# A change to a kernel

A Trainium2 kernel in raw Bass. Each change is traced through the code before it is run; then its result is given, and at the end why.

## The inputs

From the reference program:

~~~python
D_MODEL = 1024
BATCH = 1
SEQ = 512
DEPTH = 1
EPS = 1e-6
NEG_INF = -1e30
A_HEADS = 8
A_HEAD_DIM = 64
A_WIDTH = A_HEADS * A_HEAD_DIM
DILATED_PATTERNS = ((128, 1), (512, 4), (2048, 16))
A_BLOCK = 64
REL_BUCKETS = 32
REL_MAX_DISTANCE = 1024
B_HEADS = 8
B_Q_LORA = 256
B_KV_LORA = 128
B_QK_NOPE = 64
B_QK_ROPE = 32
B_V_DIM = 64
B_WIDTH = B_HEADS * B_V_DIM
ROPE_THETA = 10000.0
B_Q_BLOCK = 128
MIX_WIDTH = A_WIDTH + B_WIDTH
IN_PROJ_WIDTH = 3 * A_WIDTH + B_Q_LORA + B_KV_LORA + B_QK_ROPE
N_GROUPS = 4
EXPERTS_PER_GROUP = 8
N_EXPERTS = N_GROUPS * EXPERTS_PER_GROUP
TOP_K_IN_GROUP = 2
EXPERT_FF = 256
MOE_BLOCK = 128
HG_HEADS = 8
HG_DK = 128
HG_DV = D_MODEL // HG_HEADS
HG_DIM_K = HG_HEADS * HG_DK
HG_DIM_V = HG_HEADS * HG_DV
RET_HEADS = 4
RET_DK = 256
RET_DV = 256
RET_DIM_K = RET_HEADS * RET_DK
RET_DIM_V = RET_HEADS * RET_DV
ROPE_BASE = 10000.0
MAX_POS_OFFSET = 4096
CHUNK = 64
N_EXPERTS_2 = N_GROUPS * EXPERTS_PER_GROUP
TOP_K = 2
D_EXPERT = 512
def setup_inputs(seed=0):
    out = dict(first_inputs(seed))
    for name, value in second_inputs(seed + 1).items():
        if name != "x":
            out[name + "_2"] = value
    return out
def setup_inputs(seed=0):
    import zlib
    import numpy as np
    out = dict(_drawn_inputs(seed))
    spreads = {}
    factors = {'b_router_group': 4.236, 'b_router_expert': 5.145, 'b_group_2': 3.414}
    for name, (base, spread) in spreads.items():
        noise = np.random.default_rng([zlib.crc32(name.encode()), seed]).standard_normal(out[name].shape)
        drawn = base * np.exp(spread * noise) if base else spread * noise
        out[name] = __import__('jax').numpy.asarray(drawn.astype(out[name].dtype))
    for name, factor in factors.items():
        out[name] = (out[name] * factor).astype(out[name].dtype)
    return out
~~~

## The kernel

This version passes the check below. Parts that the changes do not touch are left out, as marked.

~~~python
from contextlib import ExitStack
import itertools
import numpy as np
import concourse.bass as bass
from concourse import mybir
F32 = mybir.dt.float32
I32 = mybir.dt.int32
ALU = mybir.AluOpType
ACT = mybir.ActivationFunctionType
AX_X = mybir.AxisListType.X
P = 128
SEQ = 512
NT = SEQ // P
D = 1024
KD = D // P
# ... lines 16 to 24 left out
REL_BUCKETS, REL_MAX = 32, 1024
B_HEADS, Q_LORA, KV_LORA, NOPE, ROPE, V_DIM = 8, 256, 128, 64, 32, 64
C_WIDTH = Q_LORA + KV_LORA + ROPE
PAIRS = A_HEADS // 2
G_HEADS = 8
LEVELS = 7
# ... lines 31 to 33 left out
HG_ORDER = (0, 4, 1, 2, 3)
# ... lines 35 to 55 left out
class Count:
    def __init__(self, sem):
        self.sem, self.base, self.n = sem, 0, 0
    def up(self, k=1):
        self.n += k
        return self.sem, k
    def now(self):
        return self.sem, self.base + self.n
    def loop(self, i, per_turn):
        self.start, self.per_turn = self.base + self.n, per_turn
        self.base, self.n = i * per_turn + self.start, 0
    def loop_end(self, turns):
        assert self.n == self.per_turn, (self.n, self.per_turn)
        self.base, self.n = 0, self.start + turns * self.per_turn
def bucket_table():
    rel = (SEQ - 1) - np.arange(2 * SEQ)
    half, exact = REL_BUCKETS // 2, REL_BUCKETS // 4
# ... lines 73 to 80 left out
def rope_tables():
    half = ROPE // 2
# ... lines 83 to 124 left out
def build(nc, A, out):
    ctx = ExitStack()
    with ctx:
# ... lines 128 to 131 left out
        bank = [ctx.enter_context(nc.psum_tensor(f"bank{b}", [P, 512], F32)) for b in range(8)]
# ... lines 133 to 136 left out
        hT = sb("hT", [P, KD, SEQ])
        gains = sb("gains", [P, 3, KD])
        stat = sb("stat", [P, 64])
        stream = sb("stream", [P, 96 * 256])
        work = sb("work", [P, 19 * 1024])
# ... lines 142 to 195 left out
        relb = work[0:REL_BUCKETS + 1, 6 * SEQ:6 * SEQ + A_HEADS]
# ... lines 197 to 199 left out
        g_row = stream[:, 23552:24576]
# ... lines 201 to 205 left out
        masks = sb("masks", [P, LEVELS, P], mybir.dt.uint8)
        masks_wide = stream[:, 8192:8192 + LEVELS * P].bitcast(I32)
        head_row = sb("head_row", [P, 6, G_HEADS])
        oTh, at = cut(0, G_HEADS, SEQ)
# ... lines 210 to 216 left out
        Q, at = cut(at, SEQ)
        F, at = cut(at, 2, SEQ)
        sig, at = cut(at, SEQ)
        sqr, at = cut(at, SEQ)
        root, at = cut(at, SEQ)
        gate, at = cut(at, SEQ)
        V, at = cut(at, NT, P)
# ... lines 224 to 237 left out
        rattn, at = cut(at, NT, SEQ)
        cosr, sinr, ang, turns_ = (stream[:, 20480 + n * SEQ:20480 + (n + 1) * SEQ] for n in range(4))
# ... lines 240 to 246 stand in the diff
        ln_row = [stream[:, 20480:21504], stream[:, 21504:22528]]
        quarter = lambda a: a.rearrange("p (k n) -> p k n", k=4)
        hT_part = {(a, b): hT[:, 4 * a:4 * a + 4, b * 256:b * 256 + 256] for a in range(2) for b in range(2)}
        hT_sum = [quarter(stream[:, a:a + D]) for a in (8192, 9216, 10240, 22528)]
        w_sum = [[quarter(stream[:, a + n * SEQ:a + n * SEQ + SEQ]) for n in range(4)] for a in (0, 2048, 4096)]
# ... lines 252 to 257 stand in the diff
        rates = sb("rates", [P, 1])
        lb_in, h_copy = sem("lb_in"), sem("h_copy")
        hg_in = [sem(f"hg_in{c}") for c in range(5)]
        lb_ready = sem("lb_ready")
        (hp_done, h_sig, h_F, h_V, h_q, h_gate, h_init, l_done, h_upd, h_base, h_far, h_av, h_sq, h_nm, h_var,
         h_root, h_fin, h_keys) = (sem(n) for n in ("hp_done h_sig h_F h_V h_q h_gate h_init l_done h_upd h_base h_far h_av"
# ... lines 264 to 277 left out
        dve_own, act_own, pool_own = Count(sem("dve_own")), Count(sem("act_own")), Count(sem("pool_own"))
        fills_ready, table_mm, table_ready = sem("fills_ready"), sem("table_mm"), sem("table_ready")
        normed, tr_done, hT_ready = (sem(n) for n in ("normed", "tr_done", "hT_ready"))
        var_ready, root_ready = sem("var_ready"), sem("root_ready")
        proj_done, q_ready, k_ready, v_ready = (sem(n) for n in ("proj_done", "q_ready", "k_ready", "v_ready"))
# ... lines 283 to 286 left out
        c_done, c_ready, c_root, cn_ready, ct_done, ct_ready = (
            sem(n) for n in ("c_done", "c_ready", "c_root", "cn_ready", "ct_done", "ct_ready"))
# ... lines 289 to 306 left out
        def attention_pe(pe):
            def project(p, c, part=0, parts=1):
                if c == 0:
                    pe.wait_ge(w_pair_in[p % 2], 48 * (p // 2) + 48)
                if p and part == 0:
                    pe.wait_ge((q_ready, k_ready, v_ready)[c], p)
# ... lines 313 to 325 left out
                if part == parts - 1:
                    last.then_inc(proj_done, 1)
            def scores(p, i):
                n = p * NT + i
                if i == 0:
                    pe.wait_ge(q_ready, queries_ready(p))
                    pe.wait_ge(k_ready, p + 1)
# ... lines 333 to 349 left out
            def sums(p):
                pe.wait_ge(sums_ready, 2 * p + 1)
                pe.wait_ge(o_ready, p)
                pe.wait_ge(v_ready, min(p + 2, PAIRS))
                if p >= PAIRS - 1:
                    pe.wait_ge(k_ready, min(p + 3, 2 * PAIRS))
# ... lines 356 to 371 left out
            def values(p, i):
                n = p * NT + i
                if i == 0:
                    pe.wait_ge(out_copied, p)
                    if is_a(p):
                        pe.wait_ge(v_ready, p + 1)
                    else:
                        pe.wait_ge(vb_ready, NT)
                pe.wait_ge(pt_ready, 2 * n + 2)
                for j in range(2):
                    col = (p % PAIRS) * P + j * A_DIM
                    last = pe.matmul(bank[4][64 * j:64 * j + 64, :], (vA if is_a(p) else vB)[:, i, col:col + A_DIM],
                                     PT[:, j, i % 2, :], start=i == 0, stop=i == NT - 1)
                last.then_inc(av_done, 1)
# ... lines 386 to 703 left out
        def attention_act(act):
# ... lines 705 to 723 left out
            def values(p):
                act.wait_ge(proj_done, 3 * p + 3)
                act.activation(vA[:, :, p * P:(p + 1) * P], bank[5][:, :].rearrange("p (a b) -> p a b", a=NT),
                               ACT.Copy).then_inc(v_ready, 1)
# ... lines 728 to 734 left out
            def second_exp(p, i):
                n = p * NT + i
                for j in range(2):
                    to = PT[:, j, i % 2, :]
# ... lines 739 to 851 left out
        def fold_dve(dve, s, i, gain, banks=None):
            for h in range(2):
                dve.wait_ge(tr_done, (s * NT + i) * 2 + h + 1)
                src = bank[banks[h] if banks else 4 + (i % 2) * 2 + h][:, :].rearrange("p (a b) -> p a b", a=NT)
# ... lines 856 to 990 left out
            def step(ins):
                ins.then_inc(*dve_own.up())
                dve.wait_ge(*dve_own.now())
# ... lines 994 to 1080 left out
            def step(ins):
                ins.then_inc(*dve_own.up())
                dve.wait_ge(*dve_own.now())
# ... lines 1084 to 1268 left out
        def experts_pe(pe, m):
            def pair(i, b, slots, y_free, tokens):
# ... lines 1271 to 1282 left out
                if not y_free:
                    pe.wait_ge(*after(first_in, m.past * 3 + 2))
# ... lines 1285 to 1290 left out
            def further(i, q, b):
                pe.wait_ge(m.xg_in[1 - b], q * 16 + 16)
                pe.sem_inc(passed, 1)
# ... lines 1294 to 1298 left out
        def experts_act(act, m):
            def pair(i, y_free):
# ... lines 1301 to 1309 left out
                act.activation(m.y[:, 0, :], bank[4][:, :], ACT.Copy).then_inc(m.y_ready, 1)
            turns(lambda i, b: pair(i, i > 0))
            spare(act, blocks_needed(act, m), lambda i, q, b: pair(i, True))
        def tokens_dve(dve, m, i, b, first_bank=0):
            dve.wait_ge(m.xt_done, i + 1)
            for half in range(2):
                src = bank[first_bank + half][:, :].rearrange("p (k t) -> p k t", k=4)
# ... lines 1317 to 1323 left out
        def lists_dve(dve, m):
            def step(ins):
                ins.then_inc(*dve_own.up())
                dve.wait_ge(*dve_own.now())
            dve.wait_ge(*after(numbered, m.past * 3 + 3))
            step(dve.tensor_copy(m.entry, bank[7][:, 0:BLOCKS]))
            step(dve.tensor_scalar(m.second, m.entry, float(SEQ), -float(SEQ), ALU.is_ge, ALU.mult))
            for h in range(2):
                half = slice(h * 64, h * 64 + 64)
                dve.tensor_tensor(m.index_f[half, 0:PAIRS_ALL], m.entry[half, h::2], m.second[half, h::2],
                                  ALU.add).then_inc(*dve_own.up())
                step(dve.tensor_scalar(m.index_f[half, PAIRS_ALL:], m.entry[half, :], 2.0, float(h), ALU.mult, ALU.add))
            dve.tensor_copy(m.index_i, m.index_f).then_inc(first_in[0], 1)
        def experts_dve(dve, m, scale_rows=lambda: None):
            def pair(i, y_free, tokens):
# ... lines 1339 to 1346 left out
                dve.tensor_copy(m.hT, bank[6][:, 0:m.ff].rearrange("p (c t) -> p c t", c=m.fc)).then_inc(m.ht_ready, 1)
# ... lines 1348 to 1357 left out
            def body(i, b):
                pair(i, i > 0, (lambda: tokens_dve(dve, m, i + 1, 1 - b)) if i < PAIRS_MAIN - 1 else lambda: None)
            def further(i, q, b):
                tokens_dve(dve, m, i, 1 - b)
                pair(i, True, lambda: None)
# ... lines 1363 to 1369 left out
        def view(start, *dims):
            one = work[:, start:start + 1]
            return bass.AP(one.tensor, one.offset, [list(one.ap[0])] + [list(d) for d in dims])
# ... lines 1373 to 1376 left out
        def all_halves(start, b, step):
            return view(start, (SEQ, 2), (2 * b, SEQ // (2 * b)), (step, b))
# ... lines 1379 to 1385 stand in the diff
                n = KD // parts
                for k in range(part * n, part * n + n):
                    last = pe.matmul(bank[4 + c % 2][:, :], w_hg[:, c, k, :], hT[:, k, :], start=k == 0, stop=k == KD - 1)
            else:
# ... lines 1390 to 1399 stand in the diff
            hg_proj(pe, 0, 1, 0, 1)
            pe.wait_ge(h_q, 1)
            hg_proj(pe, 0, 2, 0, 1)
            pe.wait_ge(h_F, 1)
            hg_proj(pe, 0, 3, 0, 1)
            def head(h, more):
# ... lines 1406 to 1413 stand in the diff
                    last = pe.matmul(bank[0][:, i * P:(i + 1) * P], ksum[:, i * P:(i + 1) * P], Q[:, i * P:(i + 1) * P],
# ... lines 1415 to 1421 stand in the diff
                    b = 1 << (n - 1)
                    if n == 2:
                        pe.wait_ge(h_base, h + 1)
                    pe.wait_ge(h_keys, h * LEVELS + n)
                    for i in range(NT):
                        last = pe.matmul(bank[n % 2][:, i * P:(i + 1) * P], keys[:, i * P:(i + 1) * P], both_queries(b, i),
# ... lines 1428 to 1451 stand in the diff
                    last = pe.matmul(bank[0][:, m * P:(m + 1) * P], X[:, arrays[0], a * P:(a + 1) * P],
# ... lines 1453 to 1459 stand in the diff
                    last = pe.matmul(bank[1 + back][:, (a % 2) * 256:(a % 2 + 1) * 256], X[:, 3 * back, a * P:(a + 1) * P],
                                     X[:, 2 - back, (1 - back) * 256:(2 - back) * 256], start=True, stop=True)
                    if a % 2:
                        last.then_inc(l_done, 1)
                pe.wait_ge(h_copy, h * LEVELS + LEVELS)
                pe.wait_ge(h_far, h * 3 + 3)
                pe.wait_ge(h_V, h + 1)
                for a in range(NT):
# ... lines 1468 to 1474 stand in the diff
                head(h, True)
            head(G_HEADS - 1, False)
        def hg_act(act):
            act.wait_ge(lb_ready, 1)
            act.activation(head_row[:, 0, :], head_row[:, 4, :], ACT.Sigmoid).then_inc(lb_ready, 1)
# ... lines 1480 to 1505 stand in the diff
                    act.wait_ge(h_init, h + 1)
                else:
                    act.wait_ge(h_upd, h * 8 + n - 1)
                dst = keys.rearrange("p (m h b) -> p m h b", h=2, b=b)
# ... lines 1510 to 1525 stand in the diff
                    act.wait_ge(l_done, h * 11 + 10 + back)
                    act.activation(attnT[:, 2 * back:2 * back + 2, (1 - back) * 256:(2 - back) * 256],
                                   bank[1 + back][:, :].rearrange("p (a t) -> p a t", a=2), ACT.Copy).then_inc(h_far, 1)
# ... lines 1529 to 1542 stand in the diff
                dve.wait_ge(*dve_own.now())
            dve.wait_ge(lb_in, 80)
            step(dve.tensor_copy(cosr, sinr.bitcast(I32)))
# ... lines 1546 to 1549 left out
            for part in TWO_PI:
                step(dve.scalar_tensor_tensor(ang, turns_, -part, ang, ALU.mult, ALU.add))
# ... lines 1552 to 1554 left out
            step(dve.tensor_tensor(cosr, cosr, turns_, ALU.subtract))
            dve.tensor_scalar(cosr, cosr, PI_BELOW, -PI_BELOW, ALU.min, ALU.max).then_inc(ang_ready, 1)
        def rotate(dve, x, own, first, out, done, is_k):
            even, odd = bank[first], bank[first + 1]
            dve.wait_ge(rp_done, x * 7 + 2 + 2 * is_k)
            for o, (ce, co, op) in enumerate(((cosr, sinr, ALU.subtract), (sinr, cosr, ALU.add))):
# ... lines 1561 to 1568 left out
        def hg_dve(dve):
            dve.wait_ge(lb_in, 80)
            dve.tensor_tensor(head_row[:, 4, :], head_row[:, 5, :], head_row[:, 4, :], ALU.subtract).then_inc(lb_ready, 1)
# ... lines 1572 to 1583 stand in the diff
                dve.wait_ge(h_q, x + 1)
                dve.tensor_scalar(T, F, head_row[:, 1, bass.ds(x, 1)], head_row[:, 0, bass.ds(x, 1)], ALU.mult,
                                  ALU.add).then_inc(*own.up())
                dve.wait_ge(*own.now())
                dve.tensor_scalar(view(x_at, (3 * SEQ, 2), (1, SEQ)), T, -1.0, 1.0, ALU.mult, ALU.add).then_inc(*own.up())
                dve.tensor_tensor(X[:, 2, :], T[:, 0, :], Q, ALU.mult)
                dve.tensor_tensor(X[:, 1, :], T[:, 1, :], Q, ALU.mult)
# ... lines 1591 to 1599 stand in the diff
                    dve.wait_ge(l_done, h * 11 + n + 1)
                    if n >= 2:
# ... lines 1602 to 1607 left out
                    elif n <= LEVELS:
                        dve.wait_ge(h_copy, h * LEVELS + n - 1)
# ... lines 1610 to 1613 left out
                    if n <= LEVELS:
                        dve.copy_predicated(tiles_diag, masks[:, n - 1, :].unsqueeze(1).to_broadcast([P, NT, P]),
                                            four_tiles(bank[n % 2])).then_inc(h_copy, 1)
                        dve.wait_ge(h_upd, h * 8 + n)
# ... lines 1618 to 1628 stand in the diff
                    arrays(h + 1, own)
                else:
# ... lines 1631 to 1635 left out
                dve.tensor_tensor(sqr, bank[3][:, :], gate, ALU.mult).then_inc(*own.up())
                dve.wait_ge(h_root, h + 1)
                dve.reciprocal(root, root).then_inc(*own.up())
# ... lines 1639 to 1645 stand in the diff
            dve_own.loop_end(G_HEADS - 1)
            head(G_HEADS - 1, False, dve_own)
# ... lines 1648 to 1655 stand in the diff
                dve.wait_ge(*own.now())
            other = hT_part[b] if b else hT_sum[0 if n == 2 else 1]
            dve.tensor_tensor(hT_sum[(0, 2, 1, 3)[n]], hT_part[a], other, ALU.subtract).then_inc(*own.up())
        def weight_sums(dve, w, sums, own):
            dve.tensor_tensor(sums[2], w(0, 0), w(1, 0), ALU.subtract).then_inc(*own.up())
            dve.wait_ge(*own.now())
            dve.tensor_tensor(sums[0], w(1, 0), w(1, 1), ALU.add).then_inc(*own.up())
            dve.wait_ge(*own.now())
            dve.tensor_tensor(sums[1], sums[0], w(0, 0), ALU.subtract).then_inc(*own.up())
            dve.wait_ge(*own.now())
            dve.tensor_tensor(sums[3], w(0, 1), sums[1], ALU.subtract).then_inc(sums_of[0], 1)
# ... lines 1667 to 1670 left out
        def five_products(pe, w, sums, banks, t, third_free=None):
            one, two, three = (bank[b][:, 0:256] for b in banks)
            product(pe, one, w(0, 0), hT_part[0, 0])
            pe.wait_ge(*after(sums_of, t + 1))
            product(pe, two, sums[1], hT_sum[1])
            if third_free:
                pe.wait_ge(*third_free)
            product(pe, three, w(0, 1), hT_part[1, 0])
            pe.wait_ge(*after(part_copied, t + 1))
            product(pe, one, sums[0], hT_sum[0])
            pe.wait_ge(*after(part_added, t * 7 + 1))
            product(pe, two, sums[2], hT_sum[2])
        def two_products(pe, w, sums, banks, t):
            one, _, three = (bank[b][:, 0:256] for b in banks)
            pe.wait_ge(*after(part_added, t * 7 + 2))
            product(pe, three, w(1, 1), hT_sum[3])
            pe.wait_ge(*after(part_added, t * 7 + 3))
            product(pe, one, sums[3], hT_part[1, 1])
        def copy_first(act, banks, t, out):
            act.wait_ge(*after(part_done, t * 7 + 1))
            act.activation(out[:, 0, 0:256], bank[banks[0]][:, 0:256], ACT.Copy).then_inc(part_copied[0], 1)
        def add_parts(dve, banks, t, out, parts):
            blocks = [[out[:, o, h * 256:h * 256 + 256] for h in range(2)] for o in range(2)]
            (c00, c01), (c10, c11) = blocks
            done = (2, 3, 4, 5, 5, 6, 7)
            sums = ((halfway, c00, 1), (c00, c00, 2), (c01, halfway, 0), (c11, c01, 1), (c10, halfway, 1), (c10, c10, 2),
                    (c01, c01, 0))
            for n in parts:
                to, x, b = sums[n]
                dve.wait_ge(*after(part_done, t * 7 + done[n]))
                if n == 0:
                    dve.wait_ge(*after(part_copied, t + 1))
                dve.wait_ge(*after(part_added, t * 7 + n))
                dve.tensor_tensor(to, x, bank[banks[b]][:, 0:256], ALU.add).then_inc(part_added[0], 1)
        RET_BANKS = ((4, 5, 6), (7, 5, 6), (4, 5, 6))
# ... lines 1706 to 1710 left out
        def ret_proj(pe, x, n, part=0, parts=1):
# ... lines 1712 to 1725 left out
        def ret_pe(pe):
# ... lines 1727 to 1731 left out
            def values(x):
                pe.wait_ge(ret_in[3], x * 16 + 16)
                for i in range(NT):
                    if i == 0:
                        pe.wait_ge(*after(part_added, x * 21 - 1))
                    for k in range(KD):
                        last = pe.matmul(bank[6 + i // 2][:, (i % 2) * R_DIM:(i % 2 + 1) * R_DIM], hT[:, k, i * P:(i + 1) * P],
                                         w_ret[:, 3, k, :], start=k == 0, stop=k == KD - 1)
                last.then_inc(rp_done, 1)
            def head(h, more):
                x = h + 1
                first = lambda q, free=None: five_products(pe, ret_w(q), w_sum[q], RET_BANKS[q], h * 3 + q, free)
                second = lambda q: two_products(pe, ret_w(q), w_sum[q], RET_BANKS[q], h * 3 + q)
                if more:
                    pe.wait_ge(r_gate, x * 2)
                    pe.wait_ge(*after(part_added, h * 21))
# ... lines 1748 to 1755 left out
                if more:
                    second(0)
                    pe.wait_ge(ret_in[1], x * 16 + 16)
                    pe.wait_ge(*after(part_added, h * 21 + 6))
# ... lines 1760 to 1767 left out
                if more:
                    second(1)
                    pe.wait_ge(ret_in[2], x * 16 + 16)
                    pe.wait_ge(*after(part_added, h * 21 + 13))
# ... lines 1772 to 1782 left out
        def ret_act(act):
# ... lines 1784 to 1787 left out
            def values(x):
                act.wait_ge(rp_done, 7 + x)
                for v in range(2):
                    last = act.activation(rV[:, 2 * v:2 * v + 2, :], bank[6 + v][:, :].rearrange("p (a n) -> p a n", a=2), ACT.Copy)
                last.then_inc(r_V, 1)
# ... lines 1793 to 1817 left out
        def ret_dve(dve):
            dve.sem_inc(r_fin, 1)
            def gates(x, src):
                for v in range(2):
                    dve.wait_ge(r_sig, x * 2 + 1 + v)
                    dve.scalar_tensor_tensor(rgate[:, v, :], src(v), head_row[:, 3, bass.ds(x * 2 + v, 1)],
                                             rsq[:, v, :], ALU.mult, ALU.mult).then_inc(r_gate, 1)
            def sums(x, q, own):
# ... lines 1826 to 1900 left out
        def merge_pe(pe):
            pe.wait_ge(h_fin, G_HEADS)
            with pe.Fori(0, KD // 2) as i:
                for s in range(2):
                    pe.wait_ge(mrg_in[s], i * 64 + 64)
                    pe.wait_ge(m_ready, i * 2 + s + 1)
                    sums = [w_mrg[:, s, 1, 0:4, :]] + m_sum[s][1:]
# ... lines 1908 to 1931 left out
        def merge_dve(dve):
# ... lines 1933 to 1954 left out
            for i in range(NT):
                for n in (2 * i, 2 * i + 1):
                    dve.wait_ge(wo_done, 2 * NT + n + 1)
                    half = xres[:, i, (n % 2) * 512:(n % 2 + 1) * 512]
# ... lines 1959 to 2011 left out
        def _(sp):
# ... lines 2013 to 2053 left out
            sp.wait_ge(proj_done, 3)
# ... lines 2055 to 2057 left out
            sp.wait_ge(proj_done, 6)
# ... lines 2059 to 2092 left out
            def load_hg(h, c):
                sp.dma_start(w_hg[:, c, :, :], w_in2[:, :, bass.ds(h * P + HG_COLS[c], P)]).then_inc(hg_in[c], 16)
            def load_ret(h, c):
                sp.dma_start(w_ret[:, c, :, :], w_in2[:, :, bass.ds(h * R_DIM + R_COLS[c], R_DIM)]).then_inc(ret_in[c], 16)
            def load_decay(h):
                sp.dma_start(decay.unsqueeze(1), A["c_decay"][bass.ds(h, 1)].rearrange("a p n -> p a n")).then_inc(decay_in, 16)
            def load_merge(j, s):
                for c in range(2):
                    sp.dma_start(w_mrg[:, s, c, :, :], w_in2[:, :, bass.ds(j * P + M_COLS[c], P)]).then_inc(mrg_in[s], 16)
                for c, w in ((2, "w_branch_hg_2"), (3, "w_branch_ret_2")):
                    sp.dma_start(w_mrg[:, s, c, :, :], A[w].rearrange("(c p) n -> p c n", p=P)[:, :, bass.ds(j * P, P)]).then_inc(mrg_in[s], 16)
            col = lambda a: a.rearrange("a (h p) -> p (a h)", p=P)
            for r, g in ((2, "hg_norm_g_2"), (3, "ret_norm_g_2")):
                sp.dma_start(head_row[:, r, :], col(A[g]), allow_slow_non_contiguous=True).then_inc(lb_in, 16)
            sp.dma_start(head_row[:, 4:6, :].rearrange("p a h -> p (a h)"), col(A["hg_lb_logits_2"]),
# ... lines 2108 to 2111 left out
            for c in range(5):
                load_hg(0, c)
            sp.wait_ge(mixed, NT)
# ... lines 2115 to 2124 stand in the diff
            sp.dma_start(moe2.w_r[:, :, GROUPS:], A["w_router_2"].rearrange("(p k) n -> p k n", k=KD)).then_inc(r_in, 16)
            sp.dma_start(moe2.b_r, A["b_route_2"].partition_broadcast(P).rearrange("p a n -> p (a n)")).then_inc(r_in, 16)
# ... lines 2127 to 2129 left out
            sp.wait_ge(h_fin, G_HEADS)
# ... lines 2131 to 2136 left out
            with sp.Fori(0, R_HEADS - 2) as h:
                for c in range(3):
                    sp.wait_ge(*after(part_done, h * 21 + c * 7 + 7))
# ... lines 2140 to 2144 left out
            sp.wait_ge(*after(part_done, 7 * RET_PAIRS - 7))
            load_merge(0, 0)
            sp.wait_ge(*after(part_done, 7 * RET_PAIRS))
# ... lines 2148 to 2153 left out
            with sp.Fori(0, KD // 2 - 1) as i:
# ... lines 2155 to 2160 left out
            for i in range(NT):
                sp.wait_ge(*after(x_laid, i + 1))
# ... lines 2163 to 2167 left out
            for c, g in enumerate(("ln2_g_2", "ln2_b_2")):
# ... lines 2169 to 2176 left out
        def _(pe):
            pe.wait_ge(ident_in, 16)
            norm_pe(pe, 0, lambda i: xn[:, i % 2, :], xn_ready(0))
            pe.wait_ge(hT_ready, 2 * NT)
# ... lines 2181 to 2186 left out
            pe.wait_ge(hT_ready, 6 * NT)
# ... lines 2188 to 2194 left out
        @block.gpsimd
        def _(pool):
# ... lines 2197 to 2202 stand in the diff
        def _(act):
            act.wait_ge(fills_ready, 5)
            act.activation(rsum[:, 0, 0:1], ones[:, 0:1], ACT.Sqrt)
            for i in range(NT):
# ... lines 2207 to 2209 left out
                act.activation(stat[:, i:i + 1], stat[:, i:i + 1], ACT.Sqrt, scale=1.0 / D, bias=eps[:, 0:1]).then_inc(tile_root, 1)
# ... lines 2211 to 2214 left out
            for i in range(NT):
# ... lines 2216 to 2218 left out
                act.activation(stat[:, i:i + 1], stat[:, i:i + 1], ACT.Sqrt, scale=1.0 / D, bias=eps[:, 0:1]).then_inc(tile_root, 1)
# ... lines 2220 to 2225 left out
            for i in range(NT):
                root_tile_act(act, 5, i)
                act.wait_ge(ln_ready, i + 1)
                act.activation(moe2.x_wide[:, i], xres[:, i, :].rearrange("p (q k) -> p q k", k=KD), ACT.Copy).then_inc(x_laid[0], 1)
# ... lines 2230 to 2236 left out
        def _(dve):
# ... lines 2238 to 2264 left out
            for half in range(2):
                dve.wait_ge(table_mm, 1)
                dve.tensor_copy(table[:, half * SEQ:(half + 1) * SEQ], bank[half][0:A_HEADS, :]).then_inc(table_ready, 1)
                there = table_rev[:, (1 - half) * SEQ:(2 - half) * SEQ]
                dve.tensor_copy(bass.AP(there.tensor, there.offset + SEQ - 1, [list(there.ap[0]), [-1, SEQ]]),
                                bank[half][0:A_HEADS, :]).then_inc(table_ready, 1)
# ... lines 2271 to 2273 left out
            for i in range(NT):
                for n in (2 * i, 2 * i + 1):
                    dve.wait_ge(wo_done, n + 1)
                    half = xres[:, i, (n % 2) * 512:(n % 2 + 1) * 512]
                    dve.tensor_tensor(half, half, bank[out_bank[i][n % 2]][:, :], ALU.add).then_inc(x1_ready, 1)
# ... lines 2279 to 2296 left out
            for i in range(NT):
                dve.wait_ge(*after(result_in[i], 16))
# ... lines 2299 to 2302 left out
                dve.sem_inc(mixed, 1)
# ... lines 2304 to 2317 left out
            for i in range(NT):
                dve.wait_ge(*after(result_in[i], 32))
# ... lines 2320 to 2337 left out
    up = arrays.pop("w_q_up").reshape(Q_LORA, B_HEADS, NOPE + ROPE)
# ... lines 2339 to 2349 left out
~~~

## The check

Each version is built for the chip and then run in the instruction-level simulator with its race detector on. The run must end, and the outputs must be finite and agree with the reference within bounds. A version can fail by a data race, a semaphore race, a deadlock, NaN or inf, wrong values, a read of memory that it has not written, or a refusal by the build. The simulator fills memory that was never written with NaN and refuses most reads of bytes that still belong to an earlier tile. The race detector takes semaphore waits and drains, with what follows from them, as order. Queue order serves between TensorE's matmuls and transposes, except in the row-tile case below; on another engine it does not order a compute instruction's write after an earlier compute instruction's read, whatever the distance. It also counts as data races, when nothing orders them, two engines on one PSUM bank and 32-partition quadrant, reads included; two matmuls from different row tiles of one tiling mode into one bank and quadrant; and two Pool instructions in which different Q7 cores both read or both write the same 16 partitions, the cores being counted from each operand's start partition. A wait on an engine's compute instruction covers its earlier compute instructions. Most reads of SBUF or PSUM bytes last written under another tensor's name are refused, padding included.

## Change 1, to the kernel above

~~~diff
--- before.py
+++ after.py
@@ -240,7 +240,7 @@
         merged, at = cut(stage_at, KD, SEQ)
         msig, at = cut(at, 2, 2, SEQ)
         mtmp, at = cut(at, 2, 2, SEQ)
-        w_hg = stream[:, 6144:6144 + 5 * D].rearrange("p (c k n) -> p c k n", c=5, k=KD)
+        w_hg = stream[:, 0:5 * D].rearrange("p (c k n) -> p c k n", c=5, k=KD)
         w_ret = stream[:, 11264:11264 + 8 * D].rearrange("p (c k n) -> p c k n", c=4, k=KD)
         w_mrg = stream[:, 0:8 * D].rearrange("p (s c k n) -> p s c k n", s=2, c=4, k=KD)
         w_o2 = stream[:, 12288:12288 + 8 * D].rearrange("p (k n) -> p k n", k=KD)
@@ -252,6 +252,9 @@
         m_sum = [[None] + [quarter(stream[:, a:a + SEQ]) for a in (11264, 11776, 21504)],
                  [None] + [quarter(work[:, 16384 + a * SEQ:16384 + (a + 1) * SEQ]) for a in range(3)]]
         joint = [stream[:, a:a + D].rearrange("p (o n) -> p o n", o=2) for a in (6144, 7168)]
+        hg_sum = [[quarter(work[:, 4096 + pair * 2048 + n * SEQ:4096 + pair * 2048 + (n + 1) * SEQ]) for n in range(4)]
+                  for pair in range(2)]
+        hg_out = (F, joint[0])
         halfway = stream[:, 23552:23808]
         bn = sb("bn", [P, NT, 2, 6])
         mv = sb("mv", [P, NT, 2])
@@ -1379,7 +1382,7 @@
         tiles_diag = view(attn_at, (SEQ + P, NT), (1, P))
         pairs_off = view(attn_at + P, (2 * SEQ + 2 * P, 2), (SEQ - P, 2), (1, P))
         four_tiles = lambda b: b[:, :].rearrange("p (a t) -> p a t", a=NT)
-        def hg_proj(pe, x, c, part, parts):
+        def hg_proj(pe, x, c, part, parts, to=6):
             if part == 0:
                 pe.wait_ge(hg_in[c], x * 16 + 16)
             if c < 4:
@@ -1390,10 +1393,50 @@
                 n = NT // parts
                 for i in range(part * n, part * n + n):
                     for k in range(KD):
-                        last = pe.matmul(bank[6][:, i * P:(i + 1) * P], hT[:, k, i * P:(i + 1) * P], w_hg[:, c, k, :],
+                        last = pe.matmul(bank[to][:, i * P:(i + 1) * P], hT[:, k, i * P:(i + 1) * P], w_hg[:, c, k, :],
                                          start=k == 0, stop=k == KD - 1)
             if part == parts - 1:
                 last.then_inc(hp_done, 1)
+        def after(part, n):
+            return part[0], part[1] + n
+        HG_PAIRS = ((1, 2), (0, 3))
+        HG_ISSUE = ("A1", "A2", "A3", "A4", "A5", "B1", "B2", "A6", "A7", "B3", "B4", "B5", "B6", "B7")
+        HG_ADDS = ("A0", "A1", "A2", "A3", "A4", "A5", "B0", "A6", "B1", "B2", "B3", "B4", "B5", "B6")
+        HG_ADDS_AT = {1: ("A0",), 2: ("A1", "A2"), 3: ("A3", "A4"), 4: ("A5", "B0"), 5: ("A6", "B1", "B2"), 6: ("B3", "B4"),
+                      7: ("B5", "B6")}
+        HG_FILL = {0: ("A2",), 1: ("A3", "A4"), 2: ("A5", "B1"), 3: ("B2", "A6"), 4: ("A7", "B3"), 5: ("B4", "B5"), 6: ("B6", "B7")}
+        HG_BANKS = ((4, 5, 7), (6, 2, 3))
+        h_part, h_added, h_first, h_wsum, h_xsum = (proj_done, 3 * PAIRS), (q_ready, 3 * PAIRS), (k_ready, 2 * PAIRS), (v_ready, PAIRS), (c_done, NT)
+        def hg_w(pair):
+            return lambda n, half: w_hg[:, HG_PAIRS[pair][n], 4 * half:4 * half + 4, :]
+        def product_no(h, name):
+            return after(h_part, h * 14 + HG_ISSUE.index(name) + 1)
+        def added_no(h, name):
+            return after(h_added, h * 14 + 14 + HG_ADDS.index(name) + 1)
+        def hg_product(pe, h, name):
+            letter, n = name[0], int(name[1])
+            pair = "AB".index(letter)
+            w, sums = hg_w(pair), hg_sum[pair]
+            b, weight, x = ((0, lambda: w(0, 0), hT_part[0, 0]), (1, lambda: sums[1], hT_sum[1]), (2, lambda: w(0, 1), hT_part[1, 0]),
+                            (0, lambda: sums[0], hT_sum[0]), (1, lambda: sums[2], hT_sum[2]), (2, lambda: w(1, 1), hT_sum[3]),
+                            (0, lambda: sums[3], hT_part[1, 1]))[n - 1]
+            if n == 1:
+                pe.wait_ge(*added_no(h - 1, letter + "6"))
+                pe.wait_ge(h_V, h + 1)
+                if pair:
+                    pe.wait_ge(h_gate, h + 1)
+                for c in HG_PAIRS[pair]:
+                    pe.wait_ge(hg_in[c], h * 16 + 32)
+            elif n == 2:
+                pe.wait_ge(*after(h_xsum, 1))
+                pe.wait_ge(*after(h_wsum, h * 2 + pair + 1))
+            elif n == 4:
+                pe.wait_ge(*after(h_first, h * 2 + pair + 1))
+            elif n >= 5:
+                pe.wait_ge(*added_no(h, letter + str(n - 5)))
+            for k in range(4):
+                last = pe.matmul(bank[HG_BANKS[pair][b]][:, 0:256], weight()[:, k, :], x[:, k, :], start=k == 0, stop=k == 3)
+            last.then_inc(h_part[0], 1)
         def hg_pe(pe):
             hg_proj(pe, 0, 0, 0, 1)
             hg_proj(pe, 0, 4, 0, 1)
@@ -1406,8 +1449,10 @@
                 x = h + 1
                 pe.wait_ge(h_F, x * 2)
                 if more:
-                    hg_proj(pe, x, 0, 0, 2)
+                    hg_product(pe, h, "A1")
                 else:
+                    pe.wait_ge(*added_no(G_HEADS - 2, "B6"))
+                    pe.wait_ge(h_V, G_HEADS)
                     ret_proj(pe, 0, 0, 0, 2)
                 pe.wait_ge(h_init, h + 1)
                 for i in range(NT):
@@ -1415,7 +1460,8 @@
                                      start=True, stop=True)
                 last.then_inc(l_done, 1)
                 if more:
-                    hg_proj(pe, x, 0, 1, 2)
+                    for name in HG_FILL[0]:
+                        hg_product(pe, h, name)
                 else:
                     ret_proj(pe, 0, 0, 1, 2)
                 for n in range(1, LEVELS + 1):
@@ -1428,24 +1474,14 @@
                                          start=True, stop=True)
                     last.then_inc(l_done, 1)
                     if more:
-                        c, part = HG_ORDER[(n + 1) // 2], (n + 1) % 2
-                        if n == 1:
-                            pe.wait_ge(h_V, x)
-                        if n == 3:
-                            pe.wait_ge(h_gate, h + 1)
-                        if n == 5:
-                            pe.wait_ge(h_q, x + 1)
-                        if n == 7:
-                            pe.wait_ge(h_F, x * 2 + 1)
-                            hg_proj(pe, x, 3, 0, 4)
-                            hg_proj(pe, x, 3, 1, 4)
+                        if n < LEVELS:
+                            for name in HG_FILL[n]:
+                                hg_product(pe, h, name)
                         else:
-                            hg_proj(pe, x, c, part, 2)
+                            pe.wait_ge(*added_no(h, "A6"))
+                            hg_proj(pe, x, 4, 0, 4, 4)
+                            hg_proj(pe, x, 4, 1, 4, 4)
                     elif n < LEVELS:
-                        if n == 1:
-                            pe.wait_ge(h_gate, x)
-                        if n == 3:
-                            pe.wait_ge(h_V, x)
                         ret_proj(pe, 0, (n + 1) // 2, (n + 1) % 2, 2)
                 pe.wait_ge(h_upd, h * 8 + 7)
                 for m, (a, t, arrays) in enumerate(((0, 1, (0, 2)), (1, 0, (3, 1)), (2, 3, (0, 2)), (3, 2, (3, 1)))):
@@ -1453,7 +1489,7 @@
                                      X[:, arrays[1], t * P:(t + 1) * P], start=True, stop=True)
                 last.then_inc(l_done, 1)
                 if more:
-                    hg_proj(pe, x, 3, 2, 4)
+                    hg_proj(pe, x, 4, 2, 4, 4)
                 pe.wait_ge(h_upd, h * 8 + 8)
                 for a in range(NT):
                     back = a // 2
@@ -1468,7 +1504,7 @@
                     last = pe.matmul(bank[3][:, :], V[:, a, :], attnT[:, a, :], start=a == 0, stop=a == NT - 1)
                 last.then_inc(h_av, 1)
                 if more:
-                    hg_proj(pe, x, 3, 3, 4)
+                    hg_proj(pe, x, 4, 3, 4, 4)
                 pe.wait_ge(h_sq, h + 1)
                 pe.matmul(bank[2][:, :], ones[:, :], sqr, start=True, stop=True).then_inc(h_nm, 1)
             with pe.Fori(0, G_HEADS - 1) as h:
@@ -1480,26 +1516,25 @@
             act.wait_ge(ang_ready, 1)
             act.activation(sinr, sinr, ACT.Sin)
             act.activation(cosr, cosr, ACT.Sin).then_inc(rot_ready, 1)
-            def sig_q(x, first):
-                if not first:
-                    act.wait_ge(h_gate, x)
-                act.wait_ge(hp_done, x * 5 + 1)
-                act.activation(sig, bank[4][:, :], ACT.Sigmoid).then_inc(h_sig, 1)
-            def sig_f(x, c):
-                act.wait_ge(hp_done, x * 5 + 3 + c)
+            def sig_q(x, src):
+                act.activation(sig, src, ACT.Sigmoid).then_inc(h_sig, 1)
+            def sig_gate(x, src):
+                act.wait_ge(h_q, x + 1)
+                act.activation(sig, src, ACT.Sigmoid).then_inc(h_sig, 1)
+            def values(b):
+                act.activation(V, four_tiles(bank[b]), ACT.Copy).then_inc(h_V, 1)
+            act.wait_ge(hp_done, 1)
+            sig_q(0, bank[4][:, :])
+            act.wait_ge(hp_done, 2)
+            values(6)
+            for c in range(2):
+                act.wait_ge(hp_done, 3 + c)
                 act.activation(F[:, c, :], bank[5 - c][:, :], ACT.Sigmoid).then_inc(h_F, 1)
-            def sig_gate(x):
-                act.wait_ge(h_q, x + 1)
-                act.wait_ge(hp_done, x * 5 + 5)
-                act.activation(sig, bank[5][:, :], ACT.Sigmoid).then_inc(h_sig, 1)
-            def values(x):
-                act.wait_ge(hp_done, x * 5 + 2)
-                act.activation(V, four_tiles(bank[6]), ACT.Copy).then_inc(h_V, 1)
-            sig_q(0, True)
-            values(0)
-            sig_f(0, 0)
-            sig_f(0, 1)
-            sig_gate(0)
+            act.wait_ge(hp_done, 5)
+            sig_gate(0, bank[5][:, :])
+            def first_product(h, pair):
+                act.wait_ge(*product_no(h, "AB"[pair] + "1"))
+                act.activation(hg_out[pair][:, 0, 0:256], bank[HG_BANKS[pair][0]][:, 0:256], ACT.Copy).then_inc(h_first[0], 1)
             def level_keys(h, n):
                 b = 1 << (n - 1)
                 if n == 1:
@@ -1510,16 +1545,21 @@
                 act.activation(dst, both_keys(b), ACT.Copy).then_inc(h_keys, 1)
             def head(h, more):
                 level_keys(h, 1)
+                if more:
+                    first_product(h, 0)
                 act.wait_ge(l_done, h * 11 + 1)
                 act.activation(tiles_diag, four_tiles(bank[0]), ACT.Copy).then_inc(h_base, 1)
-                if more:
-                    sig_q(h + 1, False)
                 for n in range(2, LEVELS + 1):
                     level_keys(h, n)
-                    if more and n == 5:
-                        sig_f(h + 1, 0)
+                    if more and n == 4:
+                        first_product(h, 1)
+                    if more and n == 6:
+                        act.wait_ge(*added_no(h, "A6"))
+                        act.activation(F, F, ACT.Sigmoid).then_inc(h_F, 2)
                 if more:
-                    sig_f(h + 1, 1)
+                    act.wait_ge(h_gate, h + 1)
+                    act.wait_ge(*added_no(h, "B6"))
+                    sig_q(h + 1, joint[0][:, 0, :])
                 act.wait_ge(l_done, h * 11 + 9)
                 act.activation(pairs_off, bank[0][:, :].rearrange("p (a b t) -> p a b t", a=2, b=2), ACT.Copy).then_inc(h_far, 1)
                 for back in range(2):
@@ -1529,14 +1569,30 @@
                 act.wait_ge(h_av, h + 1)
                 act.activation(sqr, bank[3][:, :], ACT.Square).then_inc(h_sq, 1)
                 if more:
-                    values(h + 1)
+                    act.wait_ge(hp_done, h + 6)
+                    values(4)
                 act.wait_ge(h_var, h + 1)
                 act.activation(root, root, ACT.Sqrt).then_inc(h_root, 1)
                 if more:
-                    sig_gate(h + 1)
+                    sig_gate(h + 1, joint[0][:, 1, :])
             with act.Fori(0, G_HEADS - 1) as h:
                 head(h, True)
             head(G_HEADS - 1, False)
+        def hg_pool(pool):
+            def step(own, out, a, b, op):
+                pool.tensor_tensor(out, a, b, op).then_inc(*own.up())
+                pool.wait_ge(*own.now())
+            with pool.Fori(0, G_HEADS - 1) as h:
+                pool_own.loop(h, 6)
+                for pair in range(2):
+                    w, sums = hg_w(pair), hg_sum[pair]
+                    for c in HG_PAIRS[pair]:
+                        pool.wait_ge(hg_in[c], h * 16 + 32)
+                    step(pool_own, sums[0], w(1, 0), w(1, 1), ALU.add)
+                    step(pool_own, sums[1], sums[0], w(0, 0), ALU.subtract)
+                    step(pool_own, sums[2], w(0, 0), w(1, 0), ALU.subtract)
+                    pool.tensor_tensor(sums[3], w(0, 1), sums[1], ALU.subtract).then_inc(h_wsum[0], 1)
+            pool_own.loop_end(G_HEADS - 1)
         def angles_dve(dve):
             def step(ins):
                 ins.then_inc(*dve_own.up())
@@ -1572,12 +1628,24 @@
             dve.wait_ge(lb_ready, 2)
             dve.tensor_scalar(head_row[:, 1, :], head_row[:, 0, :], -1.0, 1.0, ALU.mult, ALU.add).then_inc(*dve_own.up())
             dve.wait_ge(*dve_own.now())
-            def query(x):
+            def query(x, src):
                 dve.wait_ge(h_sig, x * 2 + 1)
-                dve.tensor_tensor(Q, bank[4][:, :], sig, ALU.mult).then_inc(h_q, 1)
-            def gates(x):
+                dve.tensor_tensor(Q, src, sig, ALU.mult).then_inc(h_q, 1)
+            def add_products(h, names):
+                for name in names:
+                    pair, n = "AB".index(name[0]), int(name[1])
+                    (c00, c01), (c10, c11) = ([hg_out[pair][:, o, t * 256:t * 256 + 256] for t in range(2)] for o in range(2))
+                    to, x, b = ((halfway, c00, 1), (c00, c00, 2), (c01, halfway, 0), (c11, c01, 1), (c10, halfway, 1),
+                                (c10, c10, 2), (c01, c01, 0))[n]
+                    dve.wait_ge(*product_no(h, name[0] + str((2, 3, 4, 5, 5, 6, 7)[n])))
+                    if n == 0:
+                        dve.wait_ge(*after(h_first, h * 2 + pair + 1))
+                    sem_, count = added_no(h, name)
+                    dve.wait_ge(sem_, count - 1)
+                    dve.tensor_tensor(to, x, bank[HG_BANKS[pair][b]][:, 0:256], ALU.add).then_inc(h_added[0], 1)
+            def gates(x, src):
                 dve.wait_ge(h_sig, x * 2 + 2)
-                dve.scalar_tensor_tensor(gate, bank[5][:, :], head_row[:, 2, bass.ds(x, 1)], sig, ALU.mult,
+                dve.scalar_tensor_tensor(gate, src, head_row[:, 2, bass.ds(x, 1)], sig, ALU.mult,
                                          ALU.mult).then_inc(h_gate, 1)
             def arrays(x, own):
                 dve.wait_ge(h_F, x * 2 + 2)
@@ -1591,9 +1659,16 @@
                 dve.wait_ge(*own.now())
                 dve.tensor_tensor(ksum, X[:, 0, :], X[:, 3, :], ALU.add).then_inc(h_init, 1)
             angles_dve(dve)
-            query(0)
+            dve.wait_ge(hT_ready, 6 * NT)
+            for n in range(4):
+                hT_sums(dve, n, dve_own)
+            dve.wait_ge(*dve_own.now())
+            dve.sem_inc(h_xsum[0], 1)
+            query(0, bank[4][:, :])
             arrays(0, dve_own)
-            gates(0)
+            gates(0, bank[5][:, :])
+            dve.wait_ge(h_gate, 1)
+            dve.sem_inc(h_added[0], 14)
             def head(h, more, own):
                 for n in range(1, LEVELS + 2):
                     b = 1 << (n - 1)
@@ -1618,11 +1693,10 @@
                         starts = view(t_at, (SEQ, 2), (2 * b, SEQ // (2 * b)))
                         dve.tensor_tensor(starts, starts, view(t_at + b, (SEQ, 2), (2 * b, SEQ // (2 * b))),
                                           ALU.mult).then_inc(*own.up())
-                    if n == 3 and more:
-                        query(h + 1)
-                    if 2 <= n <= 5 and not more:
-                        dve.wait_ge(hp_done, 5 * G_HEADS)
-                        hT_sums(dve, n - 2, own)
+                    if more and n <= LEVELS:
+                        add_products(h, HG_ADDS_AT[n])
+                if more:
+                    query(h + 1, joint[0][:, 0, :])
                 dve.wait_ge(h_upd, h * 8 + 8)
                 dve.wait_ge(l_done, h * 11 + 11)
                 if more:
@@ -1639,7 +1713,7 @@
                 dve.wait_ge(*own.now())
                 dve.tensor_tensor(oTh[:, bass.ds(h, 1), :], sqr.unsqueeze(1), root.unsqueeze(1), ALU.mult).then_inc(h_fin, 1)
                 if more:
-                    gates(h + 1)
+                    gates(h + 1, joint[0][:, 1, :])
             with dve.Fori(0, G_HEADS - 1) as h:
                 dve_own.loop(h, 4 + LEVELS)
                 head(h, True, dve_own)
@@ -1648,8 +1722,6 @@
         part_done, part_copied, part_added, sums_of = (s_done, 64), (exp_done, 64), (biased, 64), (added, 32)
         numbered, first_in, x_laid = (table_mm, 1), (table_ready, 4), (c_root, 1)
         result_in = [(toep_in, 16 + 32 * PAIRS), (toep_rev_in, 16 + 32 * PAIRS), (latent_in, 112), (list_zero, 32)]
-        def after(part, n):
-            return part[0], part[1] + n
         def hT_sums(dve, n, own):
             a, b = (((0, 1), (0, 0)), ((1, 1), (0, 1)), ((1, 1), None), ((1, 0), None))[n]
             if n >= 2:
@@ -2115,10 +2187,16 @@
             sp.dma_start(sinr.bitcast(I32), A["positions_2"].partition_broadcast(P).rearrange("p a n -> p (a n)")).then_inc(lb_in, 16)
             for c in range(4):
                 load_ret(0, c)
-            with sp.Fori(0, G_HEADS - 1) as h:
-                for n, c in enumerate(HG_ORDER):
-                    sp.wait_ge(hp_done, h * 5 + n + 1)
-                    load_hg(h + 1, c)
+            for n, c in enumerate(HG_ORDER):
+                sp.wait_ge(hp_done, n + 1)
+                load_hg(1, c)
+            with sp.Fori(0, G_HEADS - 2) as h:
+                for pair, last in ((0, "A7"), (1, "B7")):
+                    sp.wait_ge(*product_no(h, last))
+                    for c in reversed(HG_PAIRS[pair]):
+                        load_hg(h + 2, c)
+                sp.wait_ge(hp_done, h + 6)
+                load_hg(h + 2, 4)
             sp.dma_start(moe2.before, A["c_before"]).then_inc(route_in, 16)
             sp.dma_start(moe2.route, A["c_route"]).then_inc(route_in, 16)
             sp.dma_start(moe2.w_r[:, :, 0:GROUPS], A["w_group_2"].rearrange("(p k) n -> p k n", k=KD)).then_inc(r_in, 16)
@@ -2197,6 +2275,7 @@
             squares_pool(pool)
             route_pool(pool, moe1)
             experts_pool(pool, moe1)
+            hg_pool(pool)
             route_pool(pool, moe2)
             experts_pool(pool, moe2)
         @block.scalar
~~~

### Trace

1. Hunks in order.
   - `w_hg` moves from `stream` 6144..11264 to 0..5120.
   - New `hg_sum` lies in `work` 4096..8192. `hg_out` is `F` and `joint[0]` (`stream` 6144..7168).
   - `hg_proj` gains `to`. `after` moves up. `hg_product` and its tables appear, with banks (4,5,7) and (6,2,3) and counts reused on `proj_done`, `q_ready`, `k_ready`, `v_ready`, `c_done`.
   - PE heads issue 14 seven-product steps, then the V projection into bank 4.
   - ACT copies first products and applies sigmoids from SBUF. The new `hg_pool` makes the weight sums.
   - DVE builds `hT_sums` at the start and runs 14 adds per head.
   - SP reloads weights on product counts. Pool calls `hg_pool` between the two expert phases.

2. Algebra. Pool makes s0=w10+w11, s1=s0-w00, s2=w00-w10, s3=w01-s1, as `weight_sums` does. The seven operand pairs match `five_products` and `two_products`, and the add tuple and the list (2,3,4,5,5,6,7) match `add_parts`. Pair 0 is columns 1 and 2, giving `F[:,0]` and `F[:,1]`; pair 1 is 0 and 3, giving query and gate. Values agree.

3. Do the weights survive until every reader is done? SP loads head 1 after `hp_done` 1..5, in the order 0,4,1,2,3 that PE projects. At h=0, `hg_product` and Pool wait `hg_in` at 32, which is that second load. In the Fori, h=0..5, SP waits for A7 or B7 before loading h+2 (up to 7). A7 follows A2 on PE, and A2 waited `h_wsum`, whose Pool instruction comes after the three other sums. Both readers are therefore covered. Column 4 waits `hp_done` h+6: five initial counts plus one per head gives exactly that.

4. Can Pool overwrite `hg_sum` while PE reads it? The next turn waits for the load that SP issues after A7 (or B7), so the chain is PE, SP, DMA, Pool. Within a turn each dependent sum waits `pool_own`: three steps per pair and six per turn, equal to `pool_own.loop(h, 6)`. The operands are SBUF `[P,4,128]`, legal for GpSimd.

5. Counts on `h_added`. `dve.sem_inc(h_added[0], 14)` follows `h_gate` 1. At h=0, A1 asks `added_no(-1,"A6")`, which is base-14+14+8 = base+8, and the first add asks base+14. Both hold. At h=3, A0 asks base+56, reached after three heads. At h=6, B6 ends at base+112, and the last head waits `added_no(6,"B6")`, the same number. The expression `h-1` is negative only in an intermediate.

6. Is there a cycle inside a head?
   - PE: A1, base, A2, level 1, A3 A4, level 2, A5 B1, level 3, B2 A6, level 4, A7 B3, level 5, B4 B5, level 6, B6 B7, level 7.
   - DVE at n=1 does A0 (needs A2). n=2 does A1 and A2 (A3, A4). n=3 does A3 and A4 (A5). n=4 does A5 and B0 (A6, B2, ACT copy).
   - n=5 does A6, B1, B2. B2 needs product B4, issued after level 5, which needs only the copy. n=6 needs B5; n=7 needs B6 and B7.
   - Going back, A5 needs A0 from n=1; A6 and A7 need A1 and A2 from n=2; B5 needs B0 from n=4; B6 and B7 need B1 and B2 from n=5. Each is earlier.
   - ACT waits A6 after key level 6, and level 7 keys follow; add A6 belongs to n=5. No cycle appears.

7. The head's end. DVE calls `query(h+1)` after n=8. It needs `sig_q`, which ACT issues after B6 and `h_gate` h+1. PE's far matmuls wait `h_upd` h*8+8, before query on DVE. ACT then waits `h_av` and `hp_done` h+6; PE's fourth V part follows `h_av` without waiting on `h_sq`. `sig_gate` follows `h_q`, and `gates` follows it. This completes.

8. PSUM reuse, the sharpest area.
   - Banks 2 and 3 carry B2 and B3. Before them DVE must have finished the previous head's variance and `bank[3]` times `gate`. B1 waits `h_gate` h+1, and `gates` follows those reads on DVE.
   - Later PE writes bank 2 for the far tiles and bank 3 for `h_av` after `h_upd` +8, which comes after adds B5 and B6 at n=7.
   - Bank 4: the V projection waits add A6, and the next A1 waits `h_V`.
   - Products 5, 6, 7 wait adds 0, 1, 2, which read the same bank; product 4 waits ACT's copy.
   - At h=0, bank 5's gate projection is read by ACT and DVE before the `sem_inc` of 14.
   - The Trainium skill's PSUM page makes any two engines on a bank and quadrant a collision; these waits keep them apart.

9. Last head: the removed `h_gate` and `h_V` waits guarded the old banks. The replacements, `added_no(G_HEADS - 2, "B6")` and `h_V` G_HEADS, cover all reads of banks 4 to 7. `ret_proj`'s own banks are left out.

10. SBUF overwrites on one engine.
   - `F`: the ACT copy follows `h_init`, hence DVE's read into `T`.
   - `joint[0]`: the ACT copy waits B1, which waited `h_gate` h+1, so `query` and `gates` have read it. ACT's own earlier sigmoid reads are ordered through `h_sig` and DVE.
   - `halfway`: B0 waits A5, after A4's read; the next A0 waits B6.
   - `sig`: `sig_q` waits `h_gate` h+1.
   - `Q`: rewritten after `l_done` +9, later than in the old n=3 position.
   All ordered.

11. `F` now gets `then_inc(h_F, 2)` once per head. PE waits 2x and DVE 2x+2, so the totals match. The Trainium skill's overview states that compute semaphores increment by 1. Is 2 refused? No printed check of the builder says so, and a larger step breaks no wait here, so only a small build risk remains.

12. `hT_sum` at 8192..11264 and 22528..23552 is written once, after `hT_ready` 6*NT, and no longer overlaps `w_hg`. `turns_` ends at 22528 and `halfway` begins at 23552. `masks_wide` also starts at 8192, but the old `w_hg` load overwrote it earlier still. `w_sum` shares 0..6144; the lines that write it for `ret` are left out, but DVE's retention phase follows PE counts beyond the last `w_hg` product.

13. Unseen places. `load_hg(0, c)` runs before `sp.wait_ge(mixed, NT)`, and what occupied `stream` 0..5120 until then is left out, as are SP's four lines just before. `work` 4096..8192 starts right after `oTh`, and its other names are left out. Any other wait on the smaller `hp_done` total is also unseen. No printed line shows a fault there.

14. Weighing: no race, cycle or wrong operand appears in the printed chain. The riskiest visible access is product B2 into bank 2, closed by `pe.wait_ge(h_gate, h + 1)` in B1 and by `h_upd` +8 at the other end. The largest remaining doubt is the early load into `stream` 0..5120, which would be a data race if earlier expert data were still in use. The forecast is a pass.

Verdict before the run: it passes the check (chance of passing: 68 in 100).

### Result

The version passed the check. It also gave the right result on a Trainium2 chip.

## Why change 1 passed

A near version failed with a data race:

~~~text
PsumBankConflict: PSUM bank conflict (core 0): DVE READ(bank4) and the earlier PE WRITE(bank4) both use PSUM bank 4, partitions 0-31, and nothing orders them: the earlier instruction is PE instruction #1684 and engine DVE is only synchronized with PE instructions through #1676.
Prior Instruction I-4359 :  PE Matmult out=[dt.float32@bank4_set+256:[[512, 128], [1, 256]]] in=[dt.float32@hT_set+1536:[[4096, 128], [1, 256]], dt.float32@stream_set+384:[[24576, 128], [1, 128]]] start_tensor_calc=False stop_tensor_calc=True tile_size=(128, 128) tile_position=(0, 0)  update:S[proj_done]++1
[cut]
~~~

From that version to this one (the hunks that bear on the fault; 9 others are left out):

~~~diff
--- before.py
+++ after.py
@@ -1406,5 +1406,5 @@
                       7: ("B5", "B6")}
         HG_FILL = {0: ("A2",), 1: ("A3", "A4"), 2: ("A5", "B1"), 3: ("B2", "A6"), 4: ("A7", "B3"), 5: ("B4", "B5"), 6: ("B6", "B7")}
-        HG_BANKS = (4, 5, 7)
+        HG_BANKS = ((4, 5, 7), (6, 2, 3))
         h_part, h_added, h_first, h_wsum, h_xsum = (proj_done, 3 * PAIRS), (q_ready, 3 * PAIRS), (k_ready, 2 * PAIRS), (v_ready, PAIRS), (c_done, NT)
         def hg_w(pair):
@@ -1423,4 +1423,7 @@
             if n == 1:
                 pe.wait_ge(*added_no(h - 1, letter + "6"))
+                pe.wait_ge(h_V, h + 1)
+                if pair:
+                    pe.wait_ge(h_gate, h + 1)
                 for c in HG_PAIRS[pair]:
                     pe.wait_ge(hg_in[c], h * 16 + 32)
@@ -1433,5 +1436,5 @@
                 pe.wait_ge(*added_no(h, letter + str(n - 5)))
             for k in range(4):
-                last = pe.matmul(bank[HG_BANKS[b]][:, pair * 256:pair * 256 + 256], weight()[:, k, :], x[:, k, :], start=k == 0, stop=k == 3)
+                last = pe.matmul(bank[HG_BANKS[pair][b]][:, 0:256], weight()[:, k, :], x[:, k, :], start=k == 0, stop=k == 3)
             last.then_inc(h_part[0], 1)
         def hg_pe(pe):
@@ -1475,12 +1479,8 @@
                                 hg_product(pe, h, name)
                         else:
-                            pe.wait_ge(h_V, x)
-                            hg_proj(pe, x, 4, 0, 4)
-                            hg_proj(pe, x, 4, 1, 4)
+                            pe.wait_ge(*added_no(h, "A6"))
+                            hg_proj(pe, x, 4, 0, 4, 4)
+                            hg_proj(pe, x, 4, 1, 4, 4)
                     elif n < LEVELS:
-                        if n == 1:
-                            pe.wait_ge(h_gate, x)
-                        if n == 3:
-                            pe.wait_ge(h_V, x)
                         ret_proj(pe, 0, (n + 1) // 2, (n + 1) % 2, 2)
                 pe.wait_ge(h_upd, h * 8 + 7)
@@ -1643,5 +1643,5 @@
                     sem_, count = added_no(h, name)
                     dve.wait_ge(sem_, count - 1)
-                    dve.tensor_tensor(to, x, bank[HG_BANKS[b]][:, pair * 256:pair * 256 + 256], ALU.add).then_inc(h_added[0], 1)
+                    dve.tensor_tensor(to, x, bank[HG_BANKS[pair][b]][:, 0:256], ALU.add).then_inc(h_added[0], 1)
             def gates(x, src):
                 dve.wait_ge(h_sig, x * 2 + 2)
~~~

It could most easily have broken where the two seven-product chains interleave on PE. `HG_FILL[2]` issues A5 and then B1, and nothing makes B1 wait for DVE to finish A's reads of bank 4. The line that keeps it right is `HG_BANKS = ((4, 5, 7), (6, 2, 3))`: B1 now writes bank 6.

The near version had `HG_BANKS = (4, 5, 7)`, with the pairs only in different column halves. Its message names a PE write at `bank4_set+256` with weights at `stream_set+384` and `hT_set+1536`. That is column 0, k=3, so it is B1's last matmul. The DVE read is likely add A2, which reads bank 4 at n=2 after product A4. DVE was synchronized only through #1676, before B1's #1684.

The deciding rule is in the message and on the PSUM skill page: two engines collide by bank and quadrant, even on disjoint columns. Separate columns protect nothing.

The new sharing also needs its own order. `pe.wait_ge(h_gate, h + 1)` before B1 shows that the previous head's DVE reads of banks 2 and 3 are done, and `pe.wait_ge(*added_no(h, "A6"))` that A's adds are done before the V projection writes bank 4; PE's earlier waits, on `h_keys` for level 2 and on adds B1 and B2 for products B6 and B7, already imply both.

The trace in hindsight. Step 8 decided it: it checked products 5 to 7, the `h_gate` wait and the V projection in bank 4. Yet "these waits keep them apart" leaves out the separation that matters most. A's adds and B's products are kept apart by different banks, not by a wait. Step 1 lists (4,5,7) and (6,2,3) without drawing that out.

Recounted and correct: base+8, base+14, base+56 and base+112 in step 5; six Pool steps per turn in step 4.

The pass settles, for this program, the doubts over `then_inc(h_F, 2)` in step 11 and the early load into `stream` 0..5120 in step 13. Steps 9, 12 and 13 rest partly on left-out lines, as does step 7's placing of `h_upd` +8.

To carry over. When two product chains are interleaved on PE while DVE adds drain one of them, check that PE's next write goes to another bank or quadrant or waits for that drain; separate column halves of one bank do not count.
